# A change to a kernel

A Trainium2 kernel in raw Bass. Each change is traced through the code before it is run; then its result is given, and at the end why.

## The inputs

From the reference program:

~~~python
D_MODEL = 1024
BATCH = 1
SEQ = 256
DEPTH = 1
D_MIX = 2 * D_MODEL
ML_HEADS = 4
ML_DV = D_MODEL // ML_HEADS
ML_DQK = ML_DV // 2
ML_QK = ML_HEADS * ML_DQK
ML_WIDTH = ML_HEADS * ML_DV
SSM_WIDTH = D_MIX - ML_WIDTH
SSM_HEADDIM = 64
SSM_HEADS = SSM_WIDTH // SSM_HEADDIM
SSM_GROUPS = 4
SSM_STATE = 128
SSM_CONV_DIM = SSM_WIDTH + 2 * SSM_GROUPS * SSM_STATE
CONV_K = 5
CHUNK = 128
N_EXPERTS = 64
TOP_K = 8
N_EXPERT_GROUPS = 8
TOPK_GROUPS = 4
D_EXPERT = D_MODEL // 4
ROUTED_SCALE = 2.5
MOE_BLOCK = 512
LN_EPS = 1e-5
RMS_EPS = 1e-5
ALPHA = (2 * DEPTH) ** 0.25
BETA = (8 * DEPTH) ** -0.25
IN_SIZES = (ML_QK, ML_QK, ML_WIDTH, ML_WIDTH, 2 * ML_HEADS, 2 * ML_HEADS, SSM_WIDTH, SSM_CONV_DIM, 2 * SSM_HEADS)
IN_SCALES = (D_MODEL ** -0.5,) * 8 + (0.1 * D_MODEL ** -0.5,)
IN_SPLITS = tuple(int(s) for s in np.cumsum(IN_SIZES)[:-1])
D_IN_PROJ = sum(IN_SIZES)
kernel_name = 'hymba_mlstm_mamba2_moe_encoder_block'
~~~

The reference program's inputs, by name, type and shape:

~~~text
x: float32 [1, 256, 1024]
w_in: float32 [1, 1024, 6192]
ml_i_bias: float32 [1, 8]
ml_f_bias: float32 [1, 8]
ml_norm_w: float32 [1, 1024]
conv_w: float32 [1, 5, 2048]
conv_b: float32 [1, 2048]
dt_bias: float32 [1, 32]
a_log: float32 [1, 32]
d_skip: float32 [1, 16]
ssm_norm_w: float32 [1, 1024]
w_out: float32 [1, 2048, 1024]
ln1_g: float32 [1, 1024]
ln1_b: float32 [1, 1024]
w_router: float32 [1, 1024, 64]
router_bias: float32 [1, 64]
w_exp_gate: float32 [1, 64, 1024, 256]
w_exp_up: float32 [1, 64, 1024, 256]
w_exp_down: float32 [1, 64, 256, 1024]
w_sh_gate: float32 [1, 1024, 256]
w_sh_up: float32 [1, 1024, 256]
w_sh_down: float32 [1, 256, 1024]
ln2_g: float32 [1, 1024]
ln2_b: float32 [1, 1024]
~~~

## The kernel

This version passes the check below. Parts that the changes do not touch are left out, as marked.

~~~python
from contextlib import ExitStack
import concourse.bass as bass
from concourse import mybir
F32 = mybir.dt.float32
F32R = mybir.dt.float32r
BF16 = mybir.dt.bfloat16
I32 = mybir.dt.int32
ALU = mybir.AluOpType
ACT = mybir.ActivationFunctionType
AX_X = mybir.AxisListType.X
P = 128
D = 1024
S = 256
T = S // P
KD = D // P
H = 4
DV = D // H
# ... lines 18 to 25 left out
E = 64
# ... lines 27 to 29 left out
FE = D // 4
ROUTED_SCALE = 2.5
EPS = 1e-5
ALPHA = 2 ** 0.25
# ... lines 34 to 42 left out
SLOT = 24 * KIB
O_RING = 0
O_XT = 72 * KIB
# ... lines 46 to 48 left out
O_QK = O_V + T * H * (DV + 1)
O_ST = O_QK + 8 * KIB
O_W = O_ST + 8 * KIB
O_OH = O_W + 24 * KIB
# ... lines 53 to 57 left out
O_NRM = O_HML + 8 * KIB
O_ROWS = O_NRM + 8 * KIB
# ... lines 60 to 64 left out
CUNITS = 12
# ... lines 66 to 73 left out
STATIC_B = STATIC // 2
PER = 3
RJ = 8
LOOP0 = 5
NARROW = 72
# ... lines 79 to 84 stand in the diff
    with ctx:
        def sem(name):
            return ctx.enter_context(nc.semaphore(name))
        def small(name, shape, dt=F32):
            return ctx.enter_context(nc.sbuf_tensor(name, shape, dt))
        arena = ctx.enter_context(nc.sbuf_tensor("arena", [P, O_END], F32))
        arena_at = nc.sbuf_base - 4 * O_END
        def rounded(name, off, *dims):
            assert arena_at % 32 == 0
# ... lines 94 to 104 left out
        bank = [ctx.enter_context(nc.psum_tensor(f"bank{i}", [P, 512], F32)) for i in range(8)]
        shared_w = at(O_Z, KD * 512)
        slot = [at(o, SLOT) for o in (O_RING, O_RING + SLOT, O_RING + 2 * SLOT, O_W, O_XT, O_OH)]
        xT = at(O_XT, KD, S)
        unit = [at(O_RING + i * UNIT, UNIT) for i in range(RING_U)]
        hT = at(O_XT, KD, S)
        xpad = at(O_XPAD, CT, S + 4)
        xdt = at(O_XPAD, 2, T, D)
        ln1 = at(O_XPAD, 2, D)
# ... lines 114 to 138 left out
        hh = at(O_OH, T, FE)
        sg = at(O_OH + 2 * KIB, T, FE)
        wr = at(O_OH + 6 * KIB, KD, E)
        ytmp = xs
        ws_down = at(O_NRM, 2, D)
        ln2 = at(O_NRM, 2, D)
# ... lines 145 to 162 left out
        y_hi = rounded("y_hi", O_ST, D)
        y_lo = rounded("y_lo", O_ST + D, D)
        gate = at(O_QK, T, E)
# ... lines 166 to 168 left out
        cand = at(O_QK + 448, E)
# ... lines 170 to 175 left out
        onehotT = [rounded(f"onehotT{i}", O_QK + 896 + 2 * T * NJ + i * 256, T, P) for i in range(2)]
        h_part = [nc.alloc_sbuf_tensor_at(f"h_part{i}", [P, T, D], BF16,
# ... lines 178 to 189 left out
        eid = nc.alloc_sbuf_tensor_at("eid", [P, NJ], I32, offset=arena_at + 4 * (O_ROWS + 592))
        ident = small("ident", [P, P])
        identb = small("identb", [P, P], BF16)
        negm = small("negm", [P, 2, P], BF16)
        zb = small("zb", [P, P], BF16)
# ... lines 195 to 204 left out
        stat = small("stat", [P, 8, 6])
        mv = small("mv", [P, 8, 2])
        vv = small("vv", [P, 5, 16])
# ... lines 208 to 211 left out
        selb = small("selb", [P, T, E], BF16)
        before = small("before", [P, P], BF16)
        onesb = small("onesb", [P, P], BF16)
        rounds = small("rounds", [1, 1], I32)
        need = small("need", [P, 2])
# ... lines 217 to 224 left out
        s_late = sem("s_late")
        s_xin = sem("s_xin")
        s_out = sem("s_out")
        s_shared = sem("s_shared")
        s_shdown = sem("s_shdown")
        s_pk = sem("s_pk")
        slot_gu = [sem(f"slot_gu{i}") for i in range(RING)]
# ... lines 232 to 237 stand in the diff
        tokT_read = sem("tokT_read")
        jobs_ready = sem("jobs_ready")
        prefix_ready = sem("prefix_ready")
        prefix_read = sem("prefix_read")
# ... lines 242 to 271 left out
        var_ready = sem("var_ready")
        sqrt_done = sem("sqrt_done")
# ... lines 274 to 280 left out
        sh_silu = sem("sh_silu")
# ... lines 282 to 296 left out
        hidden_ready = sem("hidden_ready")
        hidT_ready = sem("hidT_ready")
        hidT_read = sem("hidT_read")
        down_ready = sem("down_ready")
# ... lines 301 to 310 stand in the diff
        SRC = {(d, t): [b for b, (bd, _, bt, _) in enumerate(BLOCKS) if (bd, bt) == (d, t)]
               for d in range(2) for t in range(T)}
        FIRST_LOADS = STATIC + RJ * LOOP0
        FIRST_B = STATIC_B + PER * LOOP0
        USED = FIRST_LOADS // RING
        TURN_LOADS = 2 * RJ
        TURN_B = 2 * PER
        assert FIRST_LOADS % RING == 0 and FIRST_B % 2 == 1
        def uses(n, turn):
            if turn is None:
                return n // RING
            times = TURN_LOADS // RING + (1 if n % RING < TURN_LOADS % RING else 0)
            return turn * times + (USED + n // RING)
# ... lines 324 to 329 left out
        assert len(BATCHES) == FIRST_B and len(TURN) == TURN_B
        def batch_loads(b, turn):
            n, _, w = BATCHES[b] if turn is None else TURN[b]
            return list(range(n, n + w))
        def column(b, turn):
            if turn is None and b < FIRST_B:
                return BATCHES[b][1]
# ... lines 337 to 342 stand in the diff
            return TURN[(b if turn is not None else b - FIRST_B) % TURN_B][2]
        block = ctx.enter_context(nc.Block())
        @block.sync
        def _(sp):
            sp.dma_start(rc[:], a["rc"]).then_inc(s_rc, 16)
            for i in range(2):
                k = slice(i * KD // 2, (i + 1) * KD // 2)
                sp.dma_start(wgi[:, k], a["wgi"][:, k]).then_inc(s_gatew[i], 16)
                sp.dma_start(xT[:, k], a["xT"][:, k]).then_inc(s_gatew[i], 16)
            sp.dma_start(ident[:], a["ident"]).then_inc(s_ident, 16)
            for u in range(UNITS):
                if u == CONV_AT:
                    sp.dma_start(at(O_CW, CT * TAPS), a["convw"]).then_inc(s_conv, 16)
                    sp.dma_start(convb[:], a["convb"]).then_inc(s_conv, 16)
                if u >= RING_U:
                    sp.wait_ge(proj_ready, u - RING_U + 2)
                if u < CUNITS:
                    src = a["wc"][u]
                elif u < CUNITS + RUNITS:
                    src = a["wn"][u - CUNITS]
                else:
                    c = (u - CUNITS - RUNITS) * UNIT
# ... lines 365 to 370 stand in the diff
                else:
                    src = a["we"][bass.ds(e, 1)].rearrange("o p n -> (o p) n")
                sp.dma_start(slot[place][:, part], src[:, part]).then_inc(full[place], 16)
            def load_pair(b, half, turn):
                pair = batch_loads(b, turn)[2 * half:2 * half + 2]
                places = [n % RING for n in pair]
                again = uses(pair[0], turn)
                jobs = []
                for q in range(2):
                    c = column(b, turn) + (2 * half + q)
                    if turn is None and b < STATIC_B:
                        jobs.append(c)
                        continue
                    sp.reg_load(number[q], eid[0:1, c:c + 1] if turn is None else eid[0:1, bass.ds(c, 1)])
                    jobs.append(sp.snap(number[q], min_val=0, max_val=E - 1))
                sp.wait_ge(free_gu[places[0] // 2], again)
                for q, place in enumerate(places):
                    load(place, jobs[q], GU, slot_gu)
# ... lines 389 to 394 stand in the diff
            sp.wait_ge(misc_ready, M_Y + 8)
            sp.dma_start(shared_w, a["ws"][:, GU]).then_inc(s_shared, 16)
            sp.wait_ge(mix_used, 6)
            load(1, 1, GU, slot_gu)
            load(1, 1, DOWN, slot_down)
            sp.dma_start(at(O_NRM, 2 * D), a["ws"][:, DOWN]).then_inc(s_shdown, 16)
            sp.wait_ge(mix_used, OUNITS)
            load(2, 2, GU, slot_gu)
            load(2, 2, DOWN, slot_down)
            load(3, 3, GU, slot_gu)
            load(3, 3, DOWN, slot_down)
            sp.wait_ge(h_split, 7)
            sp.wait_ge(sh_gu, T)
            load(4, 4, GU, slot_gu)
            load(4, 4, DOWN, slot_down)
            sp.wait_ge(sh_tr, 1)
            load(5, 5, GU, slot_gu)
            load(5, 5, DOWN, slot_down)
            load_pair(3, 0, None)
            sp.wait_ge(table_ready, 1)
            for b in range(STATIC_B, FIRST_B):
                for half in range(width(b, None) // 2):
# ... lines 417 to 427 stand in the diff
        def _(pool):
            pool.dma_start(identb[:], a["ident"]).then_inc(s_mask, 16)
            pool.dma_start(negm[:], a["negm"]).then_inc(s_mask, 16)
            nc.gpsimd.memset(vext[:, :, :, DV:DV + 1], 1.0).then_inc(pads_ready, 1)
            nc.gpsimd.memset(xpad[:, :, 0:2], 0.0).then_inc(pads_ready, 1)
            nc.gpsimd.memset(xpad[:, :, S + 2:S + 4], 0.0).then_inc(pads_ready, 1)
            nc.gpsimd.memset(zb[:], 0.0).then_inc(pads_ready, 1)
            nc.gpsimd.memset(onesb[:], 1.0).then_inc(pads_ready, 1)
            pool.dma_start(dsk[:], a["dsk"].to_broadcast([P, SH])).then_inc(s_vec, 16)
            pool.dma_start(rbias[:], a["rbias"].to_broadcast([P, E])).then_inc(s_vec, 16)
            pool.dma_start(at(O_NRM, 2 * D), a["nrm"].to_broadcast([P, 2 * D])).then_inc(s_vec, 16)
            pool.dma_start(before[:], a["before"]).then_inc(s_vec, 16)
            pool.wait_ge(weight_ready, NB)
            pool.dma_start(at(O_ST, T * D), a["x"]).then_inc(s_xin, 16)
            pool.wait_ge(ssm_ready, 2 * G)
            pool.dma_start(at(O_XPAD, 2 * D), a["ln"][:, 0:2 * D].to_broadcast([P, 2 * D])).then_inc(s_late, 16)
# ... lines 444 to 448 left out
            nc.gpsimd.tensor_tensor(h_rest[:, 0, :], h[:, 0, :], h_part[0][:, 0, :], ALU.subtract).then_inc(h_split, 1)
            pool.wait_ge(h_ready, T)
            pool.dma_start(pk, a["pk"]).then_inc(s_pk, 16)
            for t in range(T):
                pool.wait_ge(sh_silu, t + 1)
# ... lines 454 to 459 stand in the diff
                if n == 2:
                    pe.wait_ge(gate_read, 1)
                elif n > 2:
                    pe.wait_ge(proj_evac, n - 2)
# ... lines 464 to 467 left out
            def project_unit(n, fam=None):
# ... lines 469 to 476 left out
                for j in range(2):
                    for k in range(KD):
                        if u < CUNITS:
                            wk = w[:, (j * KD + k) * P:(j * KD + k + 1) * P]
# ... lines 481 to 484 left out
                        mm = nc.tensor.matmul(bank[n % 2][:, j * S:(j + 1) * S], wk, xk,
                                              start=(k == 0), stop=(k == KD - 1))
                        if j == 1 and k == KD - 1:
# ... lines 488 to 490 left out
            def decay_block(fam, b):
# ... lines 492 to 497 left out
                for j in range(4):
                    mm = nc.tensor.matmul(ps[:, j * P:(j + 1) * P], oneh[r, 4 * fam + j, :],
                                          expo[r, t * P:(t + 1) * P], start=(j == 0), stop=(j == 3 and not diag),
                                          skip_group_check=True)
                if diag:
                    mm = nc.tensor.matmul(ps[:, :].rearrange("p (j t) -> p j t", j=4), identb[:],
                                          negm[:, d:d + 1, :].to_broadcast([P, 4, P]), start=False, stop=True,
                                          skip_group_check=True)
                mm.then_inc(decay_ready, 1)
            for k in range(KD):
                if k % (KD // 2) == 0:
                    pe.wait_ge(s_gatew[k // (KD // 2)], 32)
# ... lines 510 to 662 left out
            shared_up(0, 3, KD).then_inc(sh_gu, 1)
# ... lines 664 to 666 left out
            for t in range(T):
                for i in range(t + 1):
                    nc.tensor.matmul(bank[3][:, 128 + t * E:128 + (t + 1) * E], (before if i == t else onesb)[:],
                                     selb[:, i, :], start=(i == 0), stop=(i == t))
            for i in range(T):
                mm = nc.tensor.matmul(bank[2][0:E, 0:1], selb[:, i, :], onesb[:, 0:1],
                                      start=(i == 0), stop=(i == T - 1))
            mm.then_inc(rank_ready, 1)
            shared_up(1, 0, KD).then_inc(sh_gu, 1)
            def shared_hidden():
                pe.wait_ge(tokT_read, 2)
                for t in range(T):
                    pe.wait_ge(sh_hh, t + 1)
                    for f in range(2):
                        mm = nc.tensor.transpose(bank[3][:, (2 * f + t) * P:(2 * f + t + 1) * P],
                                                 hh[:, t, f * P:(f + 1) * P], ident[:])
                mm.then_inc(sh_tr, 1)
            def shared_down():
                pe.wait_ge(sh_hhT, 1)
                pe.wait_ge(s_shdown, 16)
                for t in range(T):
                    for half in range(2):
                        for f in range(2):
                            mm = nc.tensor.matmul(bank[4 + 2 * t + half][:, :], hhT[:, f, t * P:(t + 1) * P],
# ... lines 691 to 696 stand in the diff
                    nc.tensor.transpose(bank[3][0:E, t * P:(t + 1) * P], rk[:, t, :], ident[:])
                for t in range(T):
                    mm = nc.tensor.transpose(bank[3][0:E, S + t * P:S + (t + 1) * P], gate[:, t, :], ident[:])
                mm.then_inc(tokT_ready, 1)
            def prefixes():
                pe.wait_ge(jobs_ready, 1)
                nc.tensor.matmul(bank[2][0:E, 8:10], before[0:E, 0:E], jobs_b[0:E, :], start=True, stop=True)
                nc.tensor.matmul(bank[2][0:E, 10:12], onesb[0:E, 0:E], jobs_b[0:E, :], start=True,
                                 stop=True).then_inc(prefix_ready, 1)
            def job_tables():
                pe.wait_ge(perm_ready, 1)
                for t in range(T):
                    c = bank[2][:, t * NJ:(t + 1) * NJ]
                    nc.tensor.matmul(c, rkT[0:E, t * P:(t + 1) * P], chosen_b[0:E, :], start=True, stop=False)
                    nc.tensor.matmul(c, onesb[0:E, :], shift_b[0:E, :], start=False, stop=True)
                mm = nc.tensor.matmul(bank[2][0:1, T * NJ:(T + 1) * NJ], number_b[0:E, 0:1], chosen_b[0:E, :],
# ... lines 713 to 719 left out
            def gather(v, half):
                for k in range(4 * half, 4 * half + 4):
                    for t in range(T):
                        for i in range(3):
                            mm = nc.tensor.matmul(bank[1 + half][:, (k % 4) * P:(k % 4 + 1) * P],
                                                  h_part[i][:, t, k * P:(k + 1) * P], onehotb[v][:, t, :],
                                                  start=(t == 0 and i == 0), stop=(t == T - 1 and i == 2))
                mm.then_inc(gather_ready, 1)
            def scatter(t, v, first=False):
                for part in (y_hi, y_lo):
                    for half in range(2):
                        nc.tensor.matmul(bank[4 + 2 * t + half][:, :], onehotT[v][:, t, :],
                                         part[:, half * 512:(half + 1) * 512],
                                         start=(first and part is y_hi), stop=False, skip_group_check=True)
# ... lines 734 to 740 left out
            def batch(b, turn, v):
                p = b if turn is None else turn * TURN_B + (FIRST_B + b)
                first = turn is None and b == 0
                w = width(b, turn)
                m = P // w
                loads = batch_loads(b, turn)
                places = [n % RING for n in loads]
                rows = [slice(q * m, (q + 1) * m) for q in range(w)]
# ... lines 749 to 753 left out
                if not first:
                    pe.wait_ge(ylo_ready, p * 2 - 1)
                gather(1 - v, 1)
                if first:
                    shared_hidden()
# ... lines 759 to 766 stand in the diff
                                              start=(k == 0), stop=(k == KD - 1))
                        if k == KD - 1 and q % 2 == 1:
                            mm.then_inc(free_gu[places[q] // 2], 1)
                    if k == 3 and first:
                        pe.wait_ge(gathered, 4)
                        job_tables()
                    if k == 4:
                        pe.wait_ge(gathered, p * 2 + 3)
                        for t in range(T):
                            nc.tensor.matmul(bank[1][:, t * P:(t + 1) * P], onehotb[v][:, t, :], identb[:],
                                             start=True, stop=True)
                        c = column(b, turn)
                        table = gate if turn is None and b < STATIC_B else gateJ
                        cols = slice(c, c + w) if turn is None else bass.ds(c, w)
# ... lines 781 to 784 left out
                if not first:
                    pe.wait_ge(ylo_ready, p * 2)
                    scatter(0, 1 - v, turn is None and b == 1)
# ... lines 788 to 793 left out
                    pe.wait_ge(table_ready, 1)
                    pe.wait_ge(gate_table, 1)
                else:
                    scatter(1, 1 - v, turn is None and b == 1)
# ... lines 798 to 805 stand in the diff
                            mm = nc.tensor.matmul(bank[2 + half][rows[q], :], phhT[:, f, rows[q]],
                                                  slot[places[q]][:, c:c + 512], start=(f == 0), stop=(f == 1))
                            if half == 1 and f == 1 and q % 2 == 1:
                                mm.then_inc(free_down[places[q] // 2], 1)
                    if half == 0:
                        mm.then_inc(down_ready, 1)
            for b in range(FIRST_B):
# ... lines 813 to 829 stand in the diff
            act.wait_ge(gates_z, 1)
            nc.scalar.activation(g_u, g_nz, ACT.Exp).then_inc(gates_u, 1)
            nc.scalar.activation(ea[:], rc[:, 2:3], ACT.Exp).then_inc(gates_u, 1)
            def evac(n, dst, src, scale=1.0, func=ACT.Copy):
                act.wait_ge(proj_ready, n + 1)
                nc.scalar.activation(dst, src, func, scale=scale).then_inc(proj_evac, 1)
# ... lines 836 to 839 left out
            evac(3, kT[:, 0:2, :], pair(3), scale=DQK ** -0.5)
            evac(4, kT[:, 2:4, :], pair(4), scale=DQK ** -0.5)
# ... lines 842 to 875 left out
            for g in range(G):
# ... lines 877 to 880 left out
                if g == 0:
                    act.wait_ge(var_ready, 1)
                    nc.scalar.activation(vv[:, 1, 0:8], vv[:, 0, 0:8], ACT.Sqrt).then_inc(sqrt_done, 1)
            act.wait_ge(proj_evac, OSTEP + 3)
            nc.scalar.activation(at(O_V, T * D), at(O_V, T * D), ACT.Sigmoid).then_inc(o_sig, 1)
# ... lines 886 to 892 left out
            def h_copy(t):
                for half in range(2):
                    m = M_H + 2 * t + half
                    act.wait_ge(misc_ready, m + 1)
                    nc.scalar.activation(hT[:, 4 * half:4 * half + 4, t * P:(t + 1) * P],
                                         bank[4 + m % 2][:, :].rearrange("p (k t) -> p k t", k=4), ACT.Copy
                                         ).then_inc(misc_evac, 1)
            def roots(c, count):
                act.wait_ge(var_ready, count)
                nc.scalar.activation(vv[:, 1, c], vv[:, 0, c], ACT.Sqrt).then_inc(sqrt_done, 1)
            def route_score(t):
                act.wait_ge(logit_ready, t + 1)
                nc.scalar.activation(score[:, t, :], bank[6][:, t * E:(t + 1) * E], ACT.Sigmoid
                                     ).then_inc(score_ready, 1)
# ... lines 907 to 913 stand in the diff
                nc.scalar.activation(h_part[i][:, t, :], src[:, t, :], ACT.Copy).then_inc(h_split, 1)
            roots(slice(8, 16), 2)
            roots(slice(0, 1), 3)
            act.wait_ge(h_ready, 1)
            split(0, 0, h, 0)
            h_copy(0)
            roots(slice(1, 2), 4)
# ... lines 921 to 929 left out
            nc.scalar.activation(rkT[0:E, :], bank[3][0:E, 0:S], ACT.Copy).then_inc(tokT_read, 1)
            nc.scalar.activation(gateT, bank[3][0:E, S:2 * S], ACT.Copy).then_inc(tokT_read, 1)
            def gather_copy(n, v, half):
                act.wait_ge(gather_ready, n)
                nc.scalar.activation(hc[v][:, 4 * half:4 * half + 4, :],
                                     bank[1 + half][:, :].rearrange("p (k c) -> p k c", k=4), ACT.Copy
# ... lines 936 to 940 left out
            nc.scalar.activation(hhT[:], bank[3][:, :].rearrange("p (f t) -> p f t", f=2), ACT.Copy
                                 ).then_inc(sh_hhT, 1)
            def expert_batch(b, turn, v):
                p = b if turn is None else turn * TURN_B + (FIRST_B + b)
                last = batch_loads(b, turn)[-1]
                pair = last % RING // 2
                gather_copy(p * 2 + 3, 1 - v, 0)
                gather_copy(p * 2 + 4, 1 - v, 1)
                if turn is None and b == 0:
                    act.wait_ge(rank_table, 2)
                    nc.scalar.activation(gateJ, bank[3][:, 0:T * NJ].rearrange("p (t q) -> p t q", t=T), ACT.Copy
                                         ).then_inc(gate_table, 1)
                act.wait_ge(free_gu[pair], uses(last, turn) + 1)
                if turn is not None or b > 0:
                    act.wait_ge(hidden_ready, p)
                nc.scalar.activation(psg, bank[0][:, 0:FE], ACT.Silu).then_inc(silu_done, 1)
                act.wait_ge(down_ready, p + 1)
                nc.scalar.activation(y_hi[:, 0:512], bank[2][:, :], ACT.Copy).then_inc(yhi_ready, 1)
                act.wait_ge(free_down[pair], uses(last, turn) + 1)
                nc.scalar.activation(y_hi[:, 512:D], bank[3][:, :], ACT.Copy).then_inc(yhi_ready, 1)
            for b in range(FIRST_B):
                expert_batch(b, None, b % 2)
            n_turns = act.value_load(rounds[0:1, 0:1], min_val=1, max_val=6)
# ... lines 964 to 972 stand in the diff
            chain = [0]
            def link(ins):
                ins.then_inc(s_dve, 1)
                chain[0] += 1
                dve.wait_ge(s_dve, chain[0])
            dve.wait_ge(proj_ready, 1)
            dve.wait_ge(s_rc, 16)
            link(V.tensor_scalar(g_z, bank[0][0:R, 0:S], rc[:, 0:1], rc[:, 1:2], ALU.add, ALU.mult))
            V.tensor_scalar(g_it, bank[6][:, 0:S], rc[:, 7:8], None, ALU.add).then_inc(gate_read, 1)
# ... lines 982 to 985 left out
            link(V.tensor_scalar(g_w, g_u, 2.0, None, ALU.add))
# ... lines 987 to 990 left out
            for k in range(15, 2, -2):
                link(V.scalar_tensor_tensor(out=g_p, in0=g_p, scalar=1.0 / k, in1=g_s2, op0=ALU.add, op1=ALU.mult))
            link(V.scalar_tensor_tensor(out=g_p, in0=g_p, scalar=1.0, in1=g_s, op0=ALU.add, op1=ALU.mult))
            link(V.tensor_scalar(g_w, g_z, 0.0, None, ALU.max))
            link(V.scalar_tensor_tensor(out=g_sp, in0=g_p, scalar=2.0, in1=g_w, op0=ALU.mult, op1=ALU.add))
            link(V.tensor_scalar(mcol[:], ea[:], -1.0, None, ALU.mult))
            link(V.tensor_scalar(g_dec, g_sp, mcol[:], None, ALU.mult))
            link(V.tensor_tensor_scan(g_cum[:, 0:P], g_dec[:, 0:P], g_zero[:, 0:P], 0.0, ALU.add, ALU.add))
            link(V.tensor_tensor(inic[:], g_cum[:, P - 1:P], rc[:, 5:6], ALU.mult))
            link(V.tensor_tensor_scan(g_cum[:, P:S], g_dec[:, P:S], g_zero[:, P:S], inic[:], ALU.add, ALU.add))
# ... lines 1001 to 1010 left out
            V.tensor_tensor(g_m, row_t, g_x, ALU.subtract).then_inc(em_arg, 1)
# ... lines 1012 to 1017 left out
            V.tensor_copy(oneh[:], rc[:, RC:].unsqueeze(2).to_broadcast([P, FAMS * 4, P])).then_inc(oneh_ready, 1)
            def misc_copy(m, dst, src):
                dve.wait_ge(misc_ready, m + 1)
                V.tensor_copy(dst, src).then_inc(misc_evac, 1)
# ... lines 1022 to 1025 left out
            def conv(c):
                link(V.tensor_scalar(xbc[:, c, :], xpad[:, c, 0:S], convw[:, c, 0:1], convb[:, c:c + 1],
                                     ALU.mult, ALU.add))
                for k in range(1, TAPS):
                    ins = V.scalar_tensor_tensor(out=xbc[:, c, :], in0=xpad[:, c, k:k + S],
# ... lines 1031 to 1034 left out
                ins.then_inc(conv_done, 1)
# ... lines 1036 to 1070 left out
            def dt_x(d, t):
                v = xs[:, t, :].rearrange("p (h c) -> p h c", h=SH)
                V.tensor_tensor(xdt[:, d, t, :].rearrange("p (h c) -> p h c", h=SH), v,
                                dt_col[:, t, d, :].unsqueeze(2).to_broadcast([P, SH, HP]),
# ... lines 1075 to 1077 left out
            for t in range(T):
                for hd in range(H):
                    for d in range(2):
# ... lines 1081 to 1087 left out
                        if d == 0:
                            ins = V.tensor_scalar(dst, ps[:, 0:DV], dcol[:, 1:2], None, ALU.mult)
                        else:
                            ins = V.scalar_tensor_tensor(out=dst, in0=ps[:, 0:DV], scalar=dcol[:, 1:2], in1=dst,
                                                         op0=ALU.mult, op1=ALU.add)
                        ins.then_inc(ml_read, 1)
                        n += 1
                        dve.wait_ge(ml_read, n)
                        if n % 4 == 0:
# ... lines 1097 to 1109 stand in the diff
                    if g == 0:
                        for i in range(8):
                            ins = V.bn_stats(stat[:, i, :], hml[:, i // H, (i % H) * DV:(i % H + 1) * DV])
                        link(ins)
                        for i in range(8):
                            ins = V.bn_aggr(mv[:, i, :], stat[:, i, :])
                        link(ins)
                        V.tensor_scalar(vv[:, 0, 0:8], mv[:, :, 1], EPS, None, ALU.add).then_inc(var_ready, 1)
                        dve.wait_ge(xdt_ready, 4)
                        for t in range(T):
                            v = xs[:, t, :].rearrange("p (h c) -> p h c", h=SH)
                            link(V.tensor_tensor(v, v, dsk[:].unsqueeze(2).to_broadcast([P, SH, HP]), ALU.mult))
                    if g == 1:
                        rsqrt(slice(0, 8), 1)
                        for i in range(8):
                            v = hml[:, i // H, (i % H) * DV:(i % H + 1) * DV]
                            ins = V.tensor_scalar(v, v, mv[:, i, 0:1], vv[:, 3, i:i + 1], ALU.subtract, ALU.mult)
                        link(ins)
                        for t in range(T):
                            link(V.tensor_tensor(hml[:, t, :], hml[:, t, :], nrm[:, 0, :], ALU.mult))
                else:
                    dve.wait_ge(o_sig, 1)
                    for t in range(T):
                        ins = V.tensor_tensor(hml[:, t, :], hml[:, t, :], osig[:, t, :], ALU.mult)
                    ins.then_inc(y_ready, 1)
                    for m in range(4):
                        y_copy(m)
                for t in range(T):
                    dve.wait_ge(ssm_ready, 2 * g + t + 1)
                    v = xs[:, t, g * 256:(g + 1) * 256]
                    V.tensor_tensor(v, bank[6 + t][:, 0:256], v, ALU.add).then_inc(ssm_read, 1)
# ... lines 1141 to 1145 left out
            V.tensor_scalar(vv[:, 0, 8:16], ssq[:].rearrange("p t g -> p (t g)"), 1.0 / 256, EPS, ALU.mult,
                            ALU.add).then_inc(var_ready, 1)
            dve.wait_ge(var_ready, 2)
            rsqrt(slice(8, 16), 2)
            for i in range(8):
                v = xs[:, i // G, (i % G) * 256:(i % G + 1) * 256]
                n = nrm[:, 1, (i % G) * 256:(i % G + 1) * 256]
                ins = V.scalar_tensor_tensor(out=v, in0=v, scalar=vv[:, 3, 8 + i:9 + i], in1=n,
                                             op0=ALU.mult, op1=ALU.mult)
            ins.then_inc(y_ready, 1)
            for m in range(4, 8):
                y_copy(m)
            def layer_norm(src, dst, ln, count, signal, first_bank, summed, used):
                for t in range(T):
                    dve.wait_ge(summed, used[t])
                    for half in range(2):
                        c = slice(half * 512, (half + 1) * 512)
                        link(V.scalar_tensor_tensor(out=dst[:, t, c], in0=src[:, t, c], scalar=ALPHA,
                                                    in1=bank[first_bank + 2 * t + half][:, :],
                                                    op0=ALU.mult, op1=ALU.add))
                        link(V.bn_stats(stat[:, 2 * t + half, :], dst[:, t, c]))
                    link(V.bn_aggr(mv[:, t, :], stat[:, 2 * t:2 * t + 2, :].rearrange("p a b -> p (a b)")))
                    V.tensor_scalar(vv[:, 0, t:t + 1], mv[:, t, 1:2], EPS, None, ALU.add).then_inc(var_ready, 1)
                    dve.wait_ge(var_ready, count + t)
                    v = dst[:, t, :]
                    link(V.scalar_tensor_tensor(out=v, in0=v, scalar=mv[:, t, 0:1], in1=ln[:, 0, :],
                                                op0=ALU.subtract, op1=ALU.mult))
                    rsqrt(slice(t, t + 1), count + t)
                    V.scalar_tensor_tensor(out=v, in0=v, scalar=vv[:, 3, t:t + 1], in1=ln[:, 1, :],
                                           op0=ALU.mult, op1=ALU.add).then_inc(signal, 1)
                dve.wait_ge(signal, T)
            dve.wait_ge(s_xin, 16)
            dve.wait_ge(s_late, 16)
            layer_norm(xin, h, ln1, 3, h_ready, 0, mix_used, (OUNITS - 1, OUNITS))
            def top_k(t):
                dve.wait_ge(score_ready, t + 1)
                link(V.tensor_tensor(choice, score[:, t, :], rbias[:], ALU.add))
                for g in range(EG):
                    ins = V.max(top8[:, g, :], choice[:, g * 8:(g + 1) * 8])
                link(ins)
                link(V.tensor_tensor(grp[:, 0:EG], top8[:, :, 0], top8[:, :, 1], ALU.add))
# ... lines 1187 to 1190 left out
                link(V.tensor_tensor(cand.rearrange("p (g e) -> p g e", g=EG),
                                     choice.rearrange("p (g e) -> p g e", g=EG),
                                     gsc[:, 1, :].unsqueeze(2).to_broadcast([P, EG, 8]), ALU.add))
                link(V.max(gt8[:], cand))
                link(V.match_replace(marked, gt8[:], cand, BIG))
                V.tensor_scalar(selb[:, t, :], marked, BIG, None, ALU.is_ge).then_inc(sel_bf, 1)
                link(V.scalar_tensor_tensor(out=cand, in0=marked, scalar=BIG, in1=score[:, t, :], op0=ALU.is_ge,
# ... lines 1198 to 1204 stand in the diff
            gates(0)
            dve.wait_ge(h_split, 4)
            V.tensor_tensor(h_rest[:, 1, :], h[:, 1, :], h_part[0][:, 1, :], ALU.subtract).then_inc(h_split, 1)
            top_k(1)
            gates(1)
            dve.wait_ge(rank_ready, 1)
            for t in range(T):
                ins = V.scalar_tensor_tensor(out=rk[:, t, :], in0=bank[3][:, 128 + t * E:128 + (t + 1) * E],
                                             scalar=1.0, in1=selb[:, t, :], op0=ALU.add, op1=ALU.mult)
            ins.then_inc(rk_ready, 1)
            dve.wait_ge(rk_ready, 1)
            def one_hot(p, v, w, table, cols):
                m = P // w
                V.tensor_tensor(onehot[v][:, :, :].rearrange("p t (e m) -> p t e m", e=w),
                                iota[:, 0:m].unsqueeze(1).unsqueeze(1).to_broadcast([P, T, w, m]),
                                table[:, :, cols].unsqueeze(3).to_broadcast([P, T, w, m]),
# ... lines 1221 to 1224 left out
            one_hot(0, 0, 2, rk, slice(0, 2))
            one_hot(1, 1, 2, rk, slice(2, 4))
            dve.wait_ge(h_split, 6)
            V.tensor_tensor(h_part[2][:], h_rest[:], h_part[1][:], ALU.subtract).then_inc(h_split, 1)
            first_rank, expert = pk[:, 0:1], pk[:, 1:2]
            count, jobs, pre, turns = pc[:, 0:1], pc[:, 1:3], pc[:, 3:7], pc[:, 7:10]
# ... lines 1231 to 1238 left out
            V.tensor_copy(jobs_b[0:E, :], jobs).then_inc(jobs_ready, 1)
            wide, every = jobs[:, 0:1], jobs[:, 1:2]
            dve.wait_ge(prefix_ready, 1)
            V.tensor_copy(pre, bank[2][0:E, 8:12]).then_inc(prefix_read, 1)
# ... lines 1243 to 1263 left out
            V.scalar_tensor_tensor(out=shift_b[0:E, :], in0=narrow_m, scalar=narrow_off, in1=dist, op0=ALU.mult,
                                   op1=ALU.add).then_inc(perm_ready, 1)
# ... lines 1266 to 1269 left out
            def expert_batch(b, turn, v):
                p = b if turn is None else turn * TURN_B + (FIRST_B + b)
# ... lines 1272 to 1276 left out
                V.tensor_copy(onehotT[v][:], bank[1][:, 0:S].rearrange("p (t s) -> p t s", t=T)
# ... lines 1278 to 1280 left out
                c = column(after, turn)
                table = rk if turn is None and after < STATIC_B else rkJ
                one_hot(p + 2, v, w2, table, slice(c, c + w2) if turn is None else bass.ds(c, w2))
                dve.wait_ge(silu_done, p + 1)
                dve.wait_ge(slotT_read, p + 1)
                V.scalar_tensor_tensor(out=phh, in0=psg, scalar=gcol, in1=bank[0][:, FE:2 * FE],
# ... lines 1287 to 1289 left out
                for half in range(2):
                    dve.wait_ge(yhi_ready, p * 2 + (half + 1))
                    c = slice(half * 512, (half + 1) * 512)
                    V.tensor_tensor(y_lo[:, c], bank[2 + half][:, :], y_hi[:, c].bitcast(F32),
                                    ALU.subtract).then_inc(ylo_ready, 1)
            for b in range(FIRST_B):
                expert_batch(b, None, b % 2)
            n_turns = dve.value_load(rounds[0:1, 0:1], min_val=1, max_val=6)
            with dve.Fori(0, n_turns) as j:
# ... lines 1299 to 1305 stand in the diff
    import numpy as np
    f = np.float32
    v = {k: np.asarray(x) for k, x in v.items()}
    x = v["x"][0]
# ... lines 1310 to 1313 left out
    out["x"] = rows(x).reshape(P, T * D)
    out["xT"] = rows(x.T)
    wgi = np.zeros((D, 2, R), f)
    rc = np.zeros((R, RC + FAMS * 4), f)
    rc[:, 2] = NEG
    for d in range(2):
        for part in range(PARTS):
            m = slice(RD * d + ML0 + H * part, RD * d + ML0 + H * (part + 1))
            s = slice(RD * d + SH * part, RD * d + SH * (part + 1))
# ... lines 1323 to 1392 left out
~~~

## The check

Each version is built for the chip and then run in the instruction-level simulator with its race detector on. The run must end, and the outputs must be finite and agree with the reference within bounds. A version can fail by a data race, a semaphore race, a deadlock, NaN or inf, wrong values, a read of memory that it has not written, or a refusal by the build. The simulator fills memory that was never written with NaN and refuses most reads of bytes that still belong to an earlier tile. The race detector takes semaphore waits and drains, with what follows from them, as order. Queue order serves between TensorE's matmuls and transposes, except in the row-tile case below; on another engine it does not order a compute instruction's write after an earlier compute instruction's read, whatever the distance. It also counts as data races, when nothing orders them, two engines on one PSUM bank and 32-partition quadrant, reads included; two matmuls from different row tiles of one tiling mode into one bank and quadrant; and two Pool instructions in which different Q7 cores both read or both write the same 16 partitions, the cores being counted from each operand's start partition. A wait on an engine's compute instruction covers its earlier compute instructions. Most reads of SBUF or PSUM bytes last written under another tensor's name are refused, padding included.

## Change 1, to the kernel above

~~~diff
--- before.py
+++ after.py
@@ -79,6 +79,8 @@
 NJ = 2 * NARROW
 RING = 6
 SHARED_AFTER = 5
+RESIDUAL_AFTER = 9
+LAST = 4
 NPK = 24
 def build(nc, a, out):
     ctx = ExitStack()
@@ -232,6 +234,8 @@
         slot_down = [sem(f"slot_down{i}") for i in range(RING)]
         free_gu = [sem(f"free_gu{i}") for i in range(RING // 2)]
         free_down = [sem(f"free_down{i}") for i in range(RING // 2)]
+        last_gu = [sem(f"last_gu{q}") for q in range(LAST)]
+        last_down = [sem(f"last_down{q}") for q in range(LAST)]
         sh_down = sem("sh_down")
         rk_ready = sem("rk_ready")
         tokT_ready = sem("tokT_ready")
@@ -301,10 +305,13 @@
         yhi_ready = sem("yhi_ready")
         ylo_ready = sem("ylo_ready")
         moe_ready = sem("moe_ready")
-        out_ready = sem("out_ready")
+        out_ready = [sem(f"out_ready{t}") for t in range(T)]
+        centred = sem("centred")
+        scale_ready = sem("scale_ready")
         s_dve = sem("s_dve")
         GU = slice(0, KD * 512)
         DOWN = slice(KD * 512, SLOT)
+        GU_HALF = (slice(0, KD * 256), slice(KD * 256, KD * 512))
         CPAIR, VSTEP, ZSTEP, OSTEP = 1, 13, 17, 21
         OROWS = ((OSTEP, OSTEP + 1), (OSTEP + 2,), (OSTEP + 3,), ())
         M_COL, M_COL2, M_ST, M_CB, M_XS, M_Y, M_H = 0, 1, 2, 6, 10, 14, 22
@@ -337,6 +344,9 @@
             if turn is None:
                 return TURN[b - FIRST_B][1]
             return turn * RJ + (TURN[b % TURN_B][1] + b // TURN_B * RJ)
+        def closes(b, turn):
+            return turn is not None and b == TURN_B - 1
+        assert [n % RING for n in range(TURN_LOADS - LAST, TURN_LOADS)] == list(range(LAST))
         def width(b, turn):
             if turn is None and b < FIRST_B:
                 return BATCHES[b][2]
@@ -365,6 +375,7 @@
                     src = a["wo"][:, c:c + UNIT]
                 sp.dma_start(unit[u % RING_U], src).then_inc(unit_full[u % RING_U], 16)
             number = [sp.alloc_register(f"number{q}") for q in range(2)]
+            last_number = [sp.alloc_register(f"last_number{q}") for q in range(LAST)]
             def load(place, e, part, full):
                 if isinstance(e, int):
                     src = a["we"][e]
@@ -389,6 +400,29 @@
                 sp.wait_ge(free_down[places[0] // 2], again)
                 for q, place in enumerate(places):
                     load(place, jobs[q], DOWN, slot_down)
+            def load_last(b, turn):
+                loads = batch_loads(b, turn)
+                jobs = []
+                for q in range(LAST):
+                    sp.reg_load(last_number[q], eid[0:1, bass.ds(column(b, turn) + q, 1)])
+                    jobs.append(sp.snap(last_number[q], min_val=0, max_val=E - 1))
+                down = [slot[q][:, DOWN].rearrange("p (f n) -> p f n", f=2) for q in range(LAST)]
+                def source(q, part):
+                    return a["we"][bass.ds(jobs[q], 1)].rearrange("o p n -> (o p) n")[:, part]
+                for q in range(LAST):
+                    if q % 2 == 0:
+                        sp.wait_ge(free_gu[q // 2], uses(loads[q], turn))
+                    sp.dma_start(slot[q][:, GU_HALF[0]], source(q, GU_HALF[0])).then_inc(last_gu[q], 16)
+                for q in range(LAST):
+                    sp.dma_start(slot[q][:, GU_HALF[1]], source(q, GU_HALF[1])).then_inc(slot_gu[q], 16)
+                for q in range(LAST):
+                    if q % 2 == 0:
+                        sp.wait_ge(free_down[q // 2], uses(loads[q], turn))
+                    src = source(q, DOWN).rearrange("p (f n) -> p f n", f=2)
+                    sp.dma_start(down[q][:, :, 0:512], src[:, :, 0:512]).then_inc(last_down[q], 16)
+                for q in range(LAST):
+                    src = source(q, DOWN).rearrange("p (f n) -> p f n", f=2)
+                    sp.dma_start(down[q][:, :, 512:D], src[:, :, 512:D]).then_inc(slot_down[q], 16)
             sp.wait_ge(mix_used, 3)
             load(0, 0, GU, slot_gu)
             load(0, 0, DOWN, slot_down)
@@ -417,11 +451,12 @@
                     load_pair(b, half, None)
             n_turns = sp.value_load(rounds[0:1, 0:1], min_val=1, max_val=6)
             with sp.Fori(0, n_turns) as j:
-                for b in range(TURN_B):
+                for b in range(TURN_B - 1):
                     for half in range(width(b, j) // 2):
                         load_pair(b, half, j)
+                load_last(TURN_B - 1, j)
             for t in range(T):
-                sp.wait_ge(out_ready, t + 1)
+                sp.wait_ge(out_ready[t], 1)
                 sp.dma_start(out[0, t * P:(t + 1) * P, :], ytmp[:, t, :]).then_inc(s_out, 16)
             sp.wait_ge(s_out, 16 * T)
         @block.gpsimd
@@ -454,6 +489,11 @@
                 nc.gpsimd.tensor_tensor(hh[:, t, :], sg[:, t, :], hh[:, t, :], ALU.mult).then_inc(sh_hh, 1)
             pool.wait_ge(sh_down, 1)
             pool.dma_start(at(O_NRM, 2 * D), a["ln"][:, 2 * D:4 * D].to_broadcast([P, 2 * D])).then_inc(s_late, 16)
+            pool.wait_ge(s_late, 32)
+            pool.wait_ge(scale_ready, 1)
+            pool.wait_ge(centred, 1)
+            nc.gpsimd.scalar_tensor_tensor(out=ytmp[:, 0, :], in0=ytmp[:, 0, :], scalar=vv[:, 3, 0:1],
+                                           in1=ln2[:, 1, :], op0=ALU.mult, op1=ALU.add).then_inc(out_ready[0], 1)
         @block.tensor
         def _(pe):
             def bank_free(n):
@@ -691,6 +731,13 @@
                                                   ws_down[:, f, half * 512:(half + 1) * 512],
                                                   start=False, stop=False, skip_group_check=True)
                 mm.then_inc(sh_down, 1)
+            def residual():
+                for t in range(T):
+                    for half in range(2):
+                        for i in range(3):
+                            nc.tensor.matmul(bank[4 + 2 * t + half][:, :], identb[:],
+                                             h_part[i][:, t, half * 512:(half + 1) * 512],
+                                             start=False, stop=False, skip_group_check=True)
             def token_tables():
                 pe.wait_ge(rk_ready, 1)
                 for t in range(T):
@@ -759,8 +806,14 @@
                 else:
                     pe.wait_ge(hidden_ready, p)
                 for q in range(w):
-                    pe.wait_ge(slot_gu[places[q]], (uses(loads[q], turn) + 1) * 16)
+                    if closes(b, turn):
+                        pe.wait_ge(last_gu[q], (turn + 1) * 16)
+                    else:
+                        pe.wait_ge(slot_gu[places[q]], (uses(loads[q], turn) + 1) * 16)
                 for k in range(KD):
+                    if k == KD // 2 and closes(b, turn):
+                        for q in range(w):
+                            pe.wait_ge(slot_gu[places[q]], (uses(loads[q], turn) + 1) * 16)
                     for q in range(w):
                         mm = nc.tensor.matmul(bank[0][rows[q], :], hc[v][:, k, rows[q]],
                                               slot[places[q]][:, k * 512:(k + 1) * 512],
@@ -798,8 +851,14 @@
                 pe.wait_ge(hidT_read, p + 1)
                 pe.wait_ge(gathered, p * 2 + 4)
                 for q in range(w):
-                    pe.wait_ge(slot_down[places[q]], (uses(loads[q], turn) + 1) * 16)
+                    if closes(b, turn):
+                        pe.wait_ge(last_down[q], (turn + 1) * 16)
+                    else:
+                        pe.wait_ge(slot_down[places[q]], (uses(loads[q], turn) + 1) * 16)
                 for half in range(2):
+                    if half == 1 and closes(b, turn):
+                        for q in range(w):
+                            pe.wait_ge(slot_down[places[q]], (uses(loads[q], turn) + 1) * 16)
                     for f in range(2):
                         for q in range(w):
                             c = KD * 512 + f * D + half * 512
@@ -813,17 +872,20 @@
                 batch(b, None, b % 2)
                 if b == SHARED_AFTER:
                     shared_down()
+                if b == RESIDUAL_AFTER:
+                    residual()
             n_turns = pe.value_load(rounds[0:1, 0:1], min_val=1, max_val=6)
             with pe.Fori(0, n_turns) as j:
                 for b in range(TURN_B):
                     batch(b, j, (FIRST_B + b) % 2)
-            pe.wait_ge(ylo_ready, n_turns * (2 * TURN_B) + 2 * FIRST_B)
-            for t in range(T):
-                scatter(t, 0)
-                for half in range(2):
-                    mm = nc.tensor.matmul(bank[4 + 2 * t + half][:, :], zb[:], zb[:, 0:1].to_broadcast([P, 512]),
-                                          start=False, stop=True, skip_group_check=True)
-                mm.then_inc(moe_ready, 1)
+            for half in range(2):
+                pe.wait_ge(ylo_ready, n_turns * (2 * TURN_B) + (2 * FIRST_B - 1 + half))
+                c = slice(half * 512, (half + 1) * 512)
+                for t in range(T):
+                    nc.tensor.matmul(bank[4 + 2 * t + half][:, :], onehotT[0][:, t, :], y_hi[:, c],
+                                     start=False, stop=False, skip_group_check=True)
+                    nc.tensor.matmul(bank[4 + 2 * t + half][:, :], onehotT[0][:, t, :], y_lo[:, c],
+                                     start=False, stop=True, skip_group_check=True).then_inc(moe_ready, 1)
         @block.scalar
         def _(act):
             act.wait_ge(s_rc, 16)
@@ -907,7 +969,8 @@
             def shared_gate(t):
                 act.wait_ge(sh_gu, t + 1)
                 nc.scalar.activation(sg[:, t, :], bank[7 * t][:, 0:FE], ACT.Silu)
-                nc.scalar.activation(hh[:, t, :], bank[7 * t][:, FE:2 * FE], ACT.Copy).then_inc(sh_silu, 1)
+                nc.scalar.activation(hh[:, t, :], bank[7 * t][:, FE:2 * FE], ACT.Copy, scale=1.0 / ALPHA
+                                     ).then_inc(sh_silu, 1)
             def split(i, t, src, count):
                 if count:
                     act.wait_ge(h_split, count)
@@ -964,9 +1027,7 @@
             with act.Fori(0, n_turns) as j:
                 for b in range(TURN_B):
                     expert_batch(b, j, (FIRST_B + b) % 2)
-            for t in range(T):
-                act.wait_ge(var_ready, 5 + t)
-                nc.scalar.activation(vv[:, 1, t:t + 1], vv[:, 0, t:t + 1], ACT.Sqrt).then_inc(sqrt_done, 1)
+            roots(slice(0, T), 5)
         @block.vector
         def _(dve):
             V = nc.vector
@@ -1097,13 +1158,18 @@
                             dt_x((n // 4 - 1) % 2, (n // 4 - 1) // 2)
                         if n == 12:
                             weights(1)
-            def rsqrt(c, count):
+            def rsqrt(c, count, signal=None):
                 dve.wait_ge(sqrt_done, count)
                 link(V.reciprocal(vv[:, 3, c], vv[:, 1, c]))
                 link(V.tensor_tensor(vv[:, 4, c], vv[:, 3, c], vv[:, 3, c], ALU.mult))
                 link(V.tensor_tensor(vv[:, 4, c], vv[:, 4, c], vv[:, 0, c], ALU.mult))
                 link(V.tensor_scalar(vv[:, 4, c], vv[:, 4, c], -0.5, 1.5, ALU.mult, ALU.add))
-                link(V.tensor_tensor(vv[:, 3, c], vv[:, 3, c], vv[:, 4, c], ALU.mult))
+                ins = V.tensor_tensor(vv[:, 3, c], vv[:, 3, c], vv[:, 4, c], ALU.mult)
+                if signal is None:
+                    link(ins)
+                else:
+                    ins.then_inc(signal, 1)
+                    dve.wait_ge(signal, 1)
             for g in range(G):
                 if g < G - 1:
                     weights(g + 2)
@@ -1198,7 +1264,8 @@
                                             op1=ALU.mult, accum_out=need[:, 0:1]))
             def gates(t):
                 link(V.reciprocal(need[:, 1:2], need[:, 0:1]))
-                link(V.tensor_scalar(gate[:, t, :], cand, need[:, 1:2], ROUTED_SCALE, ALU.mult, ALU.mult))
+                link(V.tensor_scalar(gate[:, t, :], cand, need[:, 1:2], ROUTED_SCALE / ALPHA, ALU.mult,
+                                     ALU.mult))
             dve.wait_ge(s_vec, 64)
             V.memset(grp[:, EG:], -BIG)
             top_k(0)
@@ -1299,7 +1366,29 @@
                 for b in range(TURN_B):
                     expert_batch(b, j, (FIRST_B + b) % 2)
             dve.wait_ge(s_late, 32)
-            layer_norm(h, ytmp, ln2, 5, out_ready, 4, moe_ready, (1, 2))
+            for half in range(2):
+                for t in range(T):
+                    dve.wait_ge(moe_ready, 2 * half + t + 1)
+                    ins = V.bn_stats(stat[:, 2 * t + half, :], bank[4 + 2 * t + half][:, :])
+            link(ins)
+            for t in range(T):
+                ins = V.bn_aggr(mv[:, t, :], stat[:, 2 * t:2 * t + 2, :].rearrange("p a b -> p (a b)"))
+            link(ins)
+            V.tensor_scalar(vv[:, 0, 0:T], mv[:, 0:T, 1], EPS / ALPHA ** 2, None, ALU.add).then_inc(var_ready, 1)
+            dve.wait_ge(var_ready, 5)
+            def centre(t):
+                for half in range(2):
+                    c = slice(half * 512, (half + 1) * 512)
+                    ins = V.scalar_tensor_tensor(out=ytmp[:, t, c], in0=bank[4 + 2 * t + half][:, :],
+                                                 scalar=mv[:, t, 0:1], in1=ln2[:, 0, c], op0=ALU.subtract,
+                                                 op1=ALU.mult)
+                ins.then_inc(centred, 1)
+            centre(0)
+            rsqrt(slice(0, T), 5, scale_ready)
+            centre(1)
+            dve.wait_ge(centred, 2)
+            V.scalar_tensor_tensor(out=ytmp[:, 1, :], in0=ytmp[:, 1, :], scalar=vv[:, 3, 1:2], in1=ln2[:, 1, :],
+                                   op0=ALU.mult, op1=ALU.add).then_inc(out_ready[1], 1)
 NAMES = ["wgi", "xT", "wc", "wn", "wo", "ws", "we", "before", "rc", "ident", "negm", "convw", "convb", "dsk", "rbias",
          "nrm", "ln", "x", "wr", "pk"]
 def layout(**v):
~~~

### Trace

1. Hunks in order.
- Constants `RESIDUAL_AFTER = 9`, `LAST = 4`.
- New semaphores `last_gu[4]`, `last_down[4]`, `out_ready[2]`, `centred`, `scale_ready`; new `GU_HALF`.
- `closes(b, turn)` and an assert on the last four places.
- SP: four registers, `load_last` (slots 0..3 in halves), `load_last` at the end of each turn, out DMA on `out_ready[t]`.
- Pool: a final `scalar_tensor_tensor` on `ytmp[:, 0]`.
- PE: `residual()` into banks 4..7, half-slot waits in `batch`, new tail with `moe_ready` per bank.
- ACT: scale 1/ALPHA on `hh`; `roots(slice(0, T), 5)`.
- DVE: `rsqrt` with optional signal, gates divided by ALPHA, new final norm reading banks 4..7.

2. Indices of the last batch. `TURN_LOADS = 16`, `TURN_B = 6`. If the last batch has width 4, its loads are 12..15, places 0,1,2,3, as the assert demands. The TURN table is left out. Two thirds of a turn at width 2 and one third at width 4 gives 2+2+4 = 8 = RJ, consistent with PER = 3. A last width of 2 would make `loads[q]` fail at q = 2, but `LAST = 4` and the assert fit width 4 at the end of the turn.

3. Are slots overwritten early? Before load 12, places 0,1 were last used by loads 6,7 and places 2,3 by loads 8,9. `sp.wait_ge(free_gu[q // 2], uses(loads[q], turn))` runs at q = 0 for pair 0 and at q = 2 for pair 1. With USED = FIRST_LOADS/6 the value is `turn*3 + USED + 2`, the number of earlier uses of that pair. The second halves are issued after both waits. DOWN has the same form with `free_down`. Closed by the waits at q % 2 == 0.

4. Do PE reads match the halves? `GU_HALF[0]` is columns 0..2047, which is k = 0..3 at 512 each; `if k == KD // 2 and closes(b, turn)` waits `slot_gu` before k = 4. DOWN viewed as (f n) with n = 1024: columns 0:512 of both f go under `last_down`. PE reads `KD * 512 + f * D + half * 512`, and half 1 first waits `slot_down`. Both fit.

5. Semaphore counts. `slot_gu[q]` still gains 16 per use, now from the second half alone, so `(uses + 1) * 16` remains right in the following turn. `last_gu[q]` gains 16 per turn; turn 0 waits 16, turn 1 waits 32, turn 5 waits 96. Can two DMAs in flight share one semaphore? The next turn's DMA on `last_gu[0]` is issued after `free_gu[0]` reaches a count that PE gives only after waiting on the previous one. No race.

6. Could the new load order deadlock? Under the old order DOWN of pair 0 preceded GU of pair 1. Now GU of pair 1 waits for `free_gu[1]` from loads 8,9, whose GU and DOWN were queued earlier by `load_pair`. DOWN of pair 0 waits on `free_down[0]` from loads 6,7, also earlier. None depends on batch 5. No cycle.

7. `residual()`. `identb` as the stationary operand with `h_part[i][:, t, half]` gives token rows by 512 columns, the same layout as `scatter` in bank `4 + 2*t + half`. The only start there is `first and part is y_hi`, at b = 1; residual comes after b = 9, so it adds. Are the parts complete? The gather of every batch reads all three, so they are live and written before b = 9. Their sum is h to about 24 bits: part 2 is `h_rest - h_part[1]`. The exact `h_split` wait before the first gather is in left-out lines, and PE has run gathers by then.

8. Algebra. ALPHA·h + m has the same norm as h + m/ALPHA with eps/ALPHA². m is gate·expert plus shared. The gate gets `ROUTED_SCALE / ALPHA`; `need` is formed before. The shared `hh` up-part gets 1/ALPHA, then is multiplied by `sg`, so linear. Eps is `EPS / ALPHA ** 2`. Residual coefficient is 1. Consistent, with nothing scaled twice.

9. PE tail. Last batch has v = (FIRST_B + 5) % 2 = 0 as FIRST_B is odd, so `onehotT[0]` is right. Total `ylo_ready` is 2·(FIRST_B + 6·n_turns); half 0 waits one less, half 1 the full count. `y_lo` half 0 was made after `yhi_ready`, so `y_hi[:, 0:512]` is covered too. During half 0 PE writes banks 4 and 6 while DVE or ACT may read bank 3: different banks. Dropping the zb matmul leaves the y_lo matmul carrying `stop=True` in each of four banks. Increment order: bank 4 →1, 6→2, 5→3, 7→4.

10. DVE statistics. `dve.wait_ge(moe_ready, 2 * half + t + 1)` with bank `4 + 2*t + half`: 4 at 1, 6 at 2, 5 at 3, 7 at 4. It matches, so no bank is shared with PE. Each `bn_stats` takes 512 fp32 columns, as before. `link(ins)` covers all four, then both `bn_aggr`. `vv[:, 0, 0:T]` and `mv[:, 0:T, 1]` are both [P, 2].

11. Root counts. `var_ready` was 1, 2, 3, 4 before, so 5 is right. ACT `roots(slice(0, T), 5)` raises `sqrt_done` to 5, and `rsqrt(..., 5, scale_ready)` waits for that. ACT overwriting `vv[:, 1]` follows DVE's old reads through `var_ready`. The final product raises `scale_ready`, which DVE also waits on.

12. Centre and finish. `centre(t)` has one PSUM input and SBUF `ln2[:, 0, c]`; `mv` is linked, and `s_late` 32 is waited. `centred` becomes 1 after tile 0 and 2 after tile 1. ytmp is written only after `moe_ready` 4, so every PE read in the loop is over. DVE finishes tile 1 after `dve.wait_ge(centred, 2)`.

13. Pool's new instruction: all operands SBUF fp32, no PSUM (the Trainium skill's PSUM page bars Pool from it). `ytmp[:, 0]` was written by DVE under `arena`, covered by `centred` 1; `vv[:, 3, 0:1]` by `scale_ready` 1; `ln2[:, 1]` by `s_late` 32, the full count of the two DMAs. DVE concurrently writes only `ytmp[:, 1]`. The Pool form of the operation is a builder matter; the Trainium skill does not list it as barred.

14. Output. SP waits `out_ready[0]` from Pool and `out_ready[1]` from DVE separately, so the two engines share no counter and no wait can be met by the wrong one. Eleven more semaphores look affordable; the declared spans are about ninety lines plus short lists.

15. Register pressure: four registers and four snapped values live over sixteen DMAs on SP. Earlier code held two. The Trainium skill gives no register limit for this; a modest residual risk.

16. Weighing: the slots, halves, counters, banks, scaling and final norm agree. The riskiest new access is Pool's in-place read of `ytmp[:, 0]` beside DVE's `centre(1)`, closed by `pool.wait_ge(centred, 1)` with `pool.wait_ge(scale_ready, 1)`. What remains is refusal by the build over the Pool operation or registers. The forecast is a pass.

Verdict before the run: it passes the check (chance of passing: 84 in 100).

### Result

The version was refused by the build.

~~~text
ValueError: I-1151: Engine Pool is invalid for TensorScalarPtr instruction. Must be DVE. A scalar_tensor_tensor runs only on the Vector engine (DVE), and the compiler refuses the program. Use nc.vector.scalar_tensor_tensor
  line 1479, in kernel: build(nc, args, out)
  line 462, in build: @block.gpsimd
  line 495, in _: nc.gpsimd.scalar_tensor_tensor(out=ytmp[:, 0, :], in0=ytmp[:, 0, :], scalar=vv[:, 3, 0:1],
~~~

## Trying a fix

The build stopped at line 495: the error for instruction I-1151 says that a `scalar_tensor_tensor`, which becomes a TensorScalarPtr instruction, runs only on DVE. The change added that call in `@block.gpsimd`, to finish tile 0 from `ytmp`, `vv` and `ln2`. Steps 13 and 16 left the operation open and forecast a pass. A repair must keep the product and sum on Pool in an accepted form. The kernel already issues `nc.gpsimd.tensor_tensor`; two of them do the work, with `vv[:, 3, 0:1]` broadcast over D. The second reads what the first wrote, so a wait must part them. `out_ready[0]` is raised by Pool alone and can serve: 1 after the product, 2 after the sum. SP must then wait for 2 on tile 0. No other printed Pool instruction has this form.

~~~diff
--- before.py
+++ after.py
@@ -457,5 +457,5 @@
                 load_last(TURN_B - 1, j)
             for t in range(T):
-                sp.wait_ge(out_ready[t], 1)
+                sp.wait_ge(out_ready[t], 2 - t)
                 sp.dma_start(out[0, t * P:(t + 1) * P, :], ytmp[:, t, :]).then_inc(s_out, 16)
             sp.wait_ge(s_out, 16 * T)
@@ -493,6 +493,8 @@
             pool.wait_ge(scale_ready, 1)
             pool.wait_ge(centred, 1)
-            nc.gpsimd.scalar_tensor_tensor(out=ytmp[:, 0, :], in0=ytmp[:, 0, :], scalar=vv[:, 3, 0:1],
-                                           in1=ln2[:, 1, :], op0=ALU.mult, op1=ALU.add).then_inc(out_ready[0], 1)
+            nc.gpsimd.tensor_tensor(ytmp[:, 0, :], ytmp[:, 0, :], vv[:, 3, 0:1].to_broadcast([P, D]),
+                                    ALU.mult).then_inc(out_ready[0], 1)
+            pool.wait_ge(out_ready[0], 1)
+            nc.gpsimd.tensor_tensor(ytmp[:, 0, :], ytmp[:, 0, :], ln2[:, 1, :], ALU.add).then_inc(out_ready[0], 1)
         @block.tensor
         def _(pe):
~~~

Pool now issues only `tensor_tensor`, a form that the kernel already builds there. Its wait orders the sum after the product, and SP waits for 2 from Pool on tile 0 and 1 from DVE on tile 1. All operands start at partition 0, and no semaphore or storage is added. The broadcast input on Pool is new, and the refusal may have hidden a later fault in the four registers or the half loads; a pass is likelier. Chance of passing: 83 in 100.

The patched version passed the check.

The run confirms that the build accepts `tensor_tensor` with the broadcast input, and the check passed; the patched version was not run on a chip. The patch cures the fault and keeps tile 0 on Pool, giving up the single fused instruction. The wait between the two was not tested alone. A repair need not keep the product and sum on Pool: the Vector engine could also finish tile 0, as it does tile 1. "Pool now issues only `tensor_tensor`": it also issues `memset` and DMAs.

## Why change 1 failed

The rule that decides the case comes from the build's message: the engine alone makes the instruction illegal, whatever its operands, semaphores and order. Before the change the printed lines kept to it, because each `scalar_tensor_tensor` was issued as `V.scalar_tensor_tensor`, with `V = nc.vector`, and Pool's printed compute was `memset` and `tensor_tensor`.

On a chip. The build refuses this version, so no program exists and nothing reaches a chip.

The trace in hindsight. Step 13 went wrong. It checked the memory space, writers and waits of the Pool instruction, then set its form aside as "a builder matter", although the check counts a refusal by the build as a failure. Step 16 named a refusal over the Pool operation as a remaining risk and still forecast a pass.

The printed code gave a warning, though not the rule: the operation was new to Pool, with nothing showing that it was allowed, while `nc.gpsimd.tensor_tensor` was already in use there.

The register risk of step 15 did not come true: the patched version keeps the four registers and passed. Step 14 counted the semaphores correctly. The change adds 4 `last_gu`, 4 `last_down`, `centred` and `scale_ready`, and turns one `out_ready` into two, so the net growth is 11; the patched version keeps them all.

To carry over. When a change moves a computation to another engine, check that the operation itself is allowed there, apart from its operands and waits: the message of this case restricts `scalar_tensor_tensor` to the Vector engine.
